# A change to a kernel

A Trainium2 kernel in Tile. Each change is traced through the code before it is run; then its result is given, and at the end why.

## The inputs

From the reference program:

~~~python
D_MODEL = 1024
BATCH = 1
SEQ = 256
DEPTH = 2
N_EVEN = (DEPTH + 1) // 2
N_ODD = DEPTH // 2
RMS_EPS = 1e-6
GDN_HEADS = 4
GDN_DK = 128
GDN_DV = 128
GDN_QK_W = GDN_HEADS * GDN_DK
GDN_V_W = GDN_HEADS * GDN_DV
GDN_CONV = 4
GDN_CHUNK = 64
POOL_WINDOWS = (2, 4, 8, 16)
POOL_GROUPS = len(POOL_WINDOWS)
POOL_GROUP_W = 128
POOL_W = POOL_GROUPS * POOL_GROUP_W
EVEN_QKV = 2 * GDN_QK_W + GDN_V_W
EVEN_IN = EVEN_QKV + GDN_V_W + 2 * GDN_HEADS + POOL_W
EVEN_OUT = GDN_V_W + POOL_W
DIL_PATTERNS = ((128, 1), (512, 4), (2048, 16))
ATT_GROUPS = len(DIL_PATTERNS)
ATT_HEADS = 8
ATT_DH = 128
ATT_W = ATT_HEADS * ATT_DH
ODD_IN = ATT_GROUPS * 3 * ATT_W
ATT_BLOCK = 128
D_FF = 2816
FFN_CONV = 3
GRID_W = 64
CTX_LEN = 256
Q_BLOCK = 128
EPS = 1e-6
ROPE_THETA = 10000.0
A_HEADS = 6
A_KV_HEADS = 2
A_GROUP = A_HEADS // A_KV_HEADS
A_HEAD_DIM = 128
A_Q_WIDTH = A_HEADS * A_HEAD_DIM
A_KV_WIDTH = A_KV_HEADS * A_HEAD_DIM
B_GROUPS = 4
B_GROUP_DIM = 64
C_HEADS = 8
C_QK_DIM = 64
def setup_inputs(seed=0):
    out = dict(first_inputs(seed))
    for name, value in second_inputs(seed + 1).items():
        if name != "x":
            out[name + "_2"] = value
    return out
def setup_inputs(seed=0):
    import zlib
    import numpy as np
    out = dict(_drawn_inputs(seed))
    spreads = {}
    factors = {'norm_mix': 4.188,
     'norm_ffn': 3.589,
     'gdn_norm': 7.6,
     'att_q_norm': 8.0,
     'att_k_norm': 8.0,
     'ffn_conv_b': 8.0,
     'c_lambda_q2_2': 8.0,
     'c_lambda_k2_2': 8.0,
     'b_ada_2': 3.149,
     'a_q_gain_2': 8.0,
     'a_k_gain_2': 8.0,
     'b_gain_2': 4.051,
     'w_group_2': 3.149,
     'b_group_2': 8.0,
     'w_router_2': 3.728,
     'b_router_2': 7.594,
     'w_gate_2': 2.824}
    for name, (base, spread) in spreads.items():
        noise = np.random.default_rng([zlib.crc32(name.encode()), seed]).standard_normal(out[name].shape)
        drawn = base * np.exp(spread * noise) if base else spread * noise
        out[name] = jnp.asarray(drawn.astype(out[name].dtype))
    for name, factor in factors.items():
        out[name] = (out[name] * factor).astype(out[name].dtype)
    return out
~~~

## The kernel

This version passes the check below. Parts that the changes do not touch are left out, as marked.

~~~python
import math
from contextlib import ExitStack
import numpy as np
import concourse.bass as bass
import concourse.tile as tile
from concourse import mybir
from concourse._compat import with_exitstack
F32 = mybir.dt.float32
F32R = mybir.dt.float32r
I32 = mybir.dt.int32
AF = mybir.ActivationFunctionType
ALU = mybir.AluOpType
AX = mybir.AxisListType
PSUM = bass.MemoryType.PSUM
DRAM = bass.MemoryType.DRAM
P = 128
D = 1024
KT = 8
T = 256
# ... lines 20 to 25 stand in the diff
LAM_INIT = 0.8 - 0.6 * math.exp(-0.3)
def _vec_layout():
    cols, at = {}, 0
    for name, n in (("c", 8), ("c2", 8), ("cc", 8), ("ada_b", 96), ("b_ada", 96), ("norm_mix", 16),
                    ("norm_ffn", 16), ("final", 8), ("gconv", 48), ("gdn_norm", 1), ("pool_scale", 4),
                    ("aq", 1), ("ak", 1), ("fconv", 132), ("fconvb", 44), ("a_q2", 1), ("a_k2", 1),
                    ("head_gain", 1), ("lam", 4), ("alog", 4), ("dtb", 4), ("rbias", 40)):
        cols[name] = (at, at + n)
        at += n
    return cols, at
VEC, NVEC = _vec_layout()
_CONSTS = (("ident", 128), ("triu", 128), ("striu", 128), ("iota", 128), ("iota4", 4), ("iota16", 16),
# ... lines 38 to 43 left out
    out, at = {}, 0
# ... lines 45 to 48 left out
def _rope_consts(dim):
# ... lines 50 to 68 left out
    return np.kron(np.eye(n, dtype=np.float32), rot).T.copy(), np.tile(cos, (n, 1)), np.tile(sin, (n, 1))
def _constants():
    i = np.arange(P)
    c = {
        "ident": np.eye(P),
# ... lines 74 to 83 left out
        same = (i[:, None] // (2 * b)) == (i[None, :] // (2 * b))
# ... lines 85 to 90 left out
    for qb, nk, name in ((0, 128, "rel0"), (1, 256, "rel1")):
        r = np.zeros((P, 3, nk), np.float32)
        qi = qb * P + i[:, None]
# ... lines 94 to 113 left out
def _chunks(w, kt, cw):
    k, n = w.shape
    nk, nc = k // (P * kt), n // cw
    a = w.reshape(nk, kt, P, nc, cw).transpose(3, 0, 2, 1, 4)
    return np.ascontiguousarray(a).reshape(nc * nk, P, kt * cw)
def _fm(v):
    return v.reshape(-1, P).T
def prepare(inputs):
# ... lines 122 to 154 left out
    qk = np.ascontiguousarray(w[:, :, :2].transpose(0, 3, 2, 1, 4)).reshape(D, 8 * 768)
    out["od_qk"] = _chunks(qk, KT, 256)
# ... lines 157 to 163 left out
    out["o2_q"] = _chunks(np.ascontiguousarray(w[:, :1024]), KT, 256)
    out["o2_k"] = _chunks(np.ascontiguousarray(w[:, 1024:2048]), KT, 256)
    out["o2_v"] = _chunks(np.ascontiguousarray(w[:, 2048:]), KT, 256)
    out["o2_out"] = _chunks(x["w_out_odd_2"][0], KT, 256)
    for l in range(2):
# ... lines 169 to 171 left out
        for n, kt, nk, cw in (("w_gate_2", 4, 2, 512), ("w_up_2", 4, 2, 512), ("w_down_2", 2, 2, 1024)):
            a = x[n][l].reshape(NE, nk, kt, P, cw).transpose(0, 1, 3, 2, 4).reshape(NE, nk, P, kt * cw)
            parts.append(a)
# ... lines 175 to 177 left out
def kernel_body(ctx: ExitStack, tc: tile.TileContext, a: dict, out: bass.AP, dbg: dict):
    nc = tc.nc
    s_, g_, t_ = nc.scalar, nc.gpsimd, nc.tensor
# ... lines 181 to 196 left out
    v_ = Fenced(nc.vector)
    q_ = Fenced(nc.sync)
    cp = ctx.enter_context(tc.tile_pool(name="cp", bufs=1))
    sm = ctx.enter_context(tc.tile_pool(name="sm", bufs=4))
# ... lines 201 to 203 left out
    def nm(s):
        uid[0] += 1
        return f"{s}_{uid[0]}"
    def psum(tag="acc"):
        return ps.tile([P, 512], F32, tag=tag, name=nm(tag), bufs={"acc": 2, "sc": 2, "tr": 4}[tag])
# ... lines 209 to 214 left out
    C = {k: kb[:, s:e] for k, (s, e) in lay.items()}
    vec = cp.tile([P, NVEC], F32, name="vec")
    nc.sync.dma_start(vec, a["vecs"])
    V = {k: vec[:, s:e] for k, (s, e) in VEC.items()}
    ident = C["ident"]
# ... lines 220 to 230 left out
    W = {"raw": ctx.enter_context(tc.tile_pool(name="wr", bufs=4)),
         "hi": ctx.enter_context(tc.tile_pool(name="wh", bufs=3))}
# ... lines 233 to 236 left out
        raw = W[pool].tile([P, 2048], F32, tag="raw", name=nm("raw"))
# ... lines 238 to 240 left out
        raw, e = re
        hi = W[pool].tile([P, 2048], F32R, tag="hi", name=nm("hi"))
# ... lines 243 to 249 left out
        def add(self, *srcs):
            self.seq += srcs
# ... lines 252 to 262 left out
    ws_ = Stream()
    fetch = ws_.get
    def split_small(pool, name, src, n):
        raw = pool.tile([P, n], F32, name=nm(name))
        nc.sync.dma_start(raw, src)
        hi = pool.tile([P, n], F32R, name=nm(name + "h"))
        lo = pool.tile([P, n], F32R, name=nm(name + "l"))
        s_.copy(hi, raw)
        v_.tensor_tensor(lo, raw, hi.bitcast(F32), op=ALU.subtract)
        return hi, lo
    def mm3(o, lh, ll, rh, rl, first, last):
        t_.matmul(o, lh, rh, start=first, stop=False)
        t_.matmul(o, lh, rl, start=False, stop=False)
        t_.matmul(o, ll, rh, start=False, stop=last)
    def block_fm(o, wh, wl, b, cw, kt, xh, xl, k0=0, first=True, last=True,
                 order=None):
        wh3 = wh.rearrange("p (k c) -> p k c", c=cw)
        wl3 = wl.rearrange("p (k c) -> p k c", c=cw)
        for i, k in enumerate(order or range(kt)):
            mm3(o, wh3[:, k, b * P:(b + 1) * P], wl3[:, k, b * P:(b + 1) * P], xh[:, k0 + k, :], xl[:, k0 + k, :],
                first and i == 0, last and i == kt - 1)
# ... lines 284 to 290 left out
    class Ada:
# ... lines 292 to 305 left out
        def flush(self):
            for i, sl in self.pending:
                v_.tensor_tensor(self.mods[i][:, sl], self.mods[i][:, sl], self.bias[:, sl], op=ALU.add)
            self.pending = []
        def step(self):
# ... lines 311 to 317 left out
            for b in range(2):
                m = 2 * self.at + b
                w = raw[:, b, :]
                for i in act:
                    col = self.mods[i][:, m:m + 1]
                    if i == 0:
                        o = w if len(act) == 1 else W["ada1"].tile([P, D], F32, tag="junk", name=nm("junk"))
                        v_.scalar_tensor_tensor(o, w, 1.0, self.rows[i], op0=ALU.mult, op1=ALU.mult, accum_out=col)
                    else:
                        g_.tensor_tensor(w, w, self.rows[i], op=ALU.mult)
                        s_.activation(w, w, AF.Copy, accum_out=col)
            self.flush()
            if self.at % 4 == 3:
                self.pending = [(i, slice(self.at // 4 * 8, self.at // 4 * 8 + 8)) for i in act]
# ... lines 332 to 336 left out
    def pump(n=1):
        for _ in range(n):
# ... lines 339 to 342 left out
    def pump_until(i, at=24):
        while adas[i].at < at:
# ... lines 345 to 347 left out
    class Side:
        width = 1
        def __init__(self):
            self.gens, self.turn = [], 0
        def add(self, g):
            self.gens.append(g)
        def tick(self, n=1):
            for _ in range(n):
                if not self.gens:
                    return
                self.turn += 1
                g = self.gens[self.turn % min(self.width, len(self.gens))]
                if next(g, self) is self:
                    self.gens.remove(g)
        def drain(self):
            while self.gens:
                self.tick()
    side = Side()
    def mod(i, which, c):
        return adas[i].mods[which][:, c * 8:(c + 1) * 8]
    def one_plus(sc, gain=None):
        t = cp.tile([P, KT], F32, name=nm("mA"))
        if gain is None:
            v_.tensor_scalar(t, sc, 1.0, None, op0=ALU.add)
        else:
            v_.scalar_tensor_tensor(t, sc, 1.0, gain, op0=ALU.add, op1=ALU.mult)
        return t
    def rsqrt(src, n, scale, eps):
        vv = sm.tile([P, 16], F32, tag="rs_v", name=nm("rsv"))[:, :n]
        hh = sm.tile([P, 16], F32, tag="rs_h", name=nm("rsh"))[:, :n]
        yi = sm.tile([P, 16], I32, tag="rs_y", name=nm("rsy"), bufs=8)[:, :n]
        tt = sm.tile([P, 16], F32, tag="rs_t", name=nm("rst"))[:, :n]
        pp = sm.tile([P, 16], F32, tag="rs_p", name=nm("rsp"))[:, :n]
        v_.tensor_scalar(vv, src, scale, eps, op0=ALU.mult, op1=ALU.add)
        v_.tensor_scalar(yi, vv.bitcast(I32), -0.5, float(0x5F3759DF), op0=ALU.mult, op1=ALU.add)
        v_.tensor_scalar(hh, vv, -0.5, None, op0=ALU.mult)
        y = yi.bitcast(F32)
        v_.tensor_tensor(tt, y, y, op=ALU.mult)
        v_.tensor_tensor(tt, tt, hh, op=ALU.mult)
        v_.scalar_tensor_tensor(y, tt, 1.5, y, op0=ALU.add, op1=ALU.mult)
        v_.tensor_tensor(tt, y, y, op=ALU.mult)
        v_.tensor_tensor(tt, tt, vv, op=ALU.mult)
        v_.tensor_scalar(pp, tt, 0.375, -1.25, op0=ALU.mult, op1=ALU.add)
        v_.tensor_tensor(tt, tt, pp, op=ALU.mult)
# ... lines 392 to 394 left out
    nq = ctx.enter_context(tc.tile_pool(name="nq", bufs=3))
    class Norm:
# ... lines 397 to 409 left out
        def finish(self):
            y = rsqrt(self.st[:, 0:2], 2, 1.0 / D, 1e-6)
            self.row = psum("tr")
            for tb in range(2):
                bcast_cols(self.row[:, tb * P:(tb + 1) * P], y[:, tb:tb + 1])
            return self
    def norm_f32(nrm, A, B, h):
        row = nrm.finish().row
        for k in range(KT):
            v_.scalar_tensor_tensor(h[:, k, :], nrm.x[:, k, :], A[:, k:k + 1], row[:, :T], op0=ALU.mult, op1=ALU.mult)
            s_.activation(h[:, k, :], h[:, k, :], AF.Identity, bias=B[:, k:k + 1])
    def norm_mod(nrm, A, B, hh, hl):
        row = nrm.finish().row
        tmps = {}
        for k in range(KT + 1):
            if k < KT:
                tmps[k] = nq.tile([P, T], F32, tag="ntmp", name=nm("ntmp"))
                v_.scalar_tensor_tensor(tmps[k], nrm.x[:, k, :], A[:, k:k + 1], row[:, :T], op0=ALU.mult, op1=ALU.mult)
                s_.activation(hh[:, k, :], tmps[k], AF.Identity, bias=B[:, k:k + 1])
            if k > 0:
                v_.scalar_tensor_tensor(hl[:, k - 1, :], tmps.pop(k - 1), B[:, k - 1:k], hh[:, k - 1, :].bitcast(F32),
                                        op0=ALU.add, op1=ALU.subtract)
    def hilo(hi, lo, src):
        s_.copy(hi, src)
        v_.tensor_tensor(lo, src, hi.bitcast(F32), op=ALU.subtract)
    def proj_add(cat_h, cat_l, streams, each=None, order=None):
        nt = cat_h.shape[-1]
        for j in range(4):
            wh, wl = fetch()
            for b in range(2):
                o = psum("sc" if b else "acc")
                block_fm(o[:, :nt], wh, wl, b, 256, KT, cat_h, cat_l, order=order)
                m = 2 * j + b
                for x, g, t0, nrm in streams:
                    v_.scalar_tensor_tensor(x[:, m, :], o[:, t0:t0 + T], g[:, m:m + 1], x[:, m, :], op0=ALU.mult,
# ... lines 445 to 448 left out
    ws_.add(*[a["ev_in"][j] for j in range(10)], *[a["ev_out"][j] for j in range(4)])
    def add_ffn(l):
        ws_.add(*[a[f"up{l}"][j] for j in range(22)], *[a[f"down{l}"][j] for j in range(16)])
    add_ffn(0)
    for h in range(8):
        ws_.add(*[a["od_qk"][3 * h + j] for j in range(3)], *[a["od_v"][2 * h + j] for j in range(2)])
    ws_.add(*[a["od_out"][j] for j in range(4)])
    add_ffn(1)
    ws_.add(a["e2_qk"][0], a["e2_vf"][0], a["e2_qk"][1], a["e2_qk"][2], a["e2_vf"][1], a["e2_qk"][3],
            *[a["e2_out"][j] for j in range(4)])
    dyn = {}
    def add_moe(l, n_static):
        n = NE + n_static
        def src(j, i):
            return a[f"moe{l}"][j, i] if j < NE else (lambda: dyn[(l, j - NE)](i))
        for j in range(n + 1):
            if j < n:
                ws_.add(*[src(j, i) for i in range(4)])
            if j > 0:
                ws_.add(*[src(j - 1, i) for i in range(4, 6)])
# ... lines 469 to 476 stand in the diff
        print("ADA", tag, [q.at for q in adas])
    first_norm = Norm(xT).all().finish()
    bst = ExitStack()
    bap = bst.enter_context(tc.tile_pool(name="bap", bufs=1, side="right"))
    bah, bal = split_small(bap, "ba", a["ev_ba"], 64)
    pump_until(0, 8)
    pw = bap.tile([P, 4, P], F32, name="pw")
    nc.scalar.dma_start(pw.rearrange("p g c -> p (g c)"), a["pool_w"])
    with ExitStack() as st:
        eo = st.enter_context(tc.tile_pool(name="eo", bufs=1))
# ... lines 487 to 490 left out
        ep = st3.enter_context(tc.tile_pool(name="ep", bufs=1))
        hh = ep.tile([P, KT, T], F32R, name="e_hh")
        hl = ep.tile([P, KT, T], F32R, name="e_hl")
        A = one_plus(mod(0, 0, 1), V["norm_mix"][:, 0:8])
        norm_mod(first_norm, A, mod(0, 0, 0), hh, hl)
# ... lines 496 to 505 left out
        def gates():
            o = psum("sc")
            for k in range(KT):
                mm3(o[:8, :T], bah[:, k * 8:(k + 1) * 8], bal[:, k * 8:(k + 1) * 8], hh[:, k, :], hl[:, k, :], k == 0,
                    k == KT - 1)
            baF = ep.tile([8, T], F32, name="baF")
            s_.copy(baF, o[:8, :T])
            pt = psum("tr")
            for tb in range(2):
                t_.transpose(pt[:, tb * 8:tb * 8 + 8], baF[:, tb * P:(tb + 1) * P], ident[:8, :8])
            yield
            ba = ep.tile([P, 2, 8], F32, name="ba")
            v_.tensor_copy(ba.rearrange("p a b -> p (a b)"), pt[:, :16])
            s_.activation(beta, ba[:, :, 0:4], AF.Exp, scale=-1.0)
# ... lines 520 to 523 left out
            s_.activation(sp, sp, AF.Exp, scale=-1.0)
            s_.activation(sp, sp, AF.Ln, bias=1.0)
            ea = ep.tile([P, 4], F32, name="ea")
            s_.activation(ea, V["alog"], AF.Exp)
            yield
            v_.tensor_scalar(beta, beta, 1.0, None, op0=ALU.add)
            v_.reciprocal(beta, beta)
# ... lines 531 to 537 left out
            yield
            v_.tensor_copy(gc.rearrange("p a b -> p (a b)"), pt[:, :12])
            v_.tensor_tensor(kd, gc[:, 2, :], gc[:, 0, :], op=ALU.subtract)
            s_.activation(kd, kd, AF.Exp)
            s_.activation(neg1, gc[:, 1, :], AF.Exp)
            yield
            v_.tensor_scalar(neg1, neg1, -1.0, None, op0=ALU.mult)
        def pooling():
            prev = pf
            for lv in range(4):
# ... lines 548 to 554 left out
                g_.tensor_tensor(pf[:, lv, :], mean, pf[:, lv, :], op=ALU.subtract)
# ... lines 556 to 559 left out
        def w2k(name, tag, bufs=1):
# ... lines 561 to 565 left out
        def mm4(lhs, rhs, tag="sc"):
# ... lines 567 to 570 left out
        def tr4(src):
            o = psum("tr")
            for h in range(4):
                t_.transpose(o[:, h * P:(h + 1) * P], src(h), ident)
            return o
        def gdn():
            y = rsqrt(stq[:, 0:16], 16, 1.0, 1e-6)
            yq = sm.tile([P, 16], F32, name=nm("yq"))
            v_.tensor_scalar(yq[:, 0:8], y[:, 0:8], GDN_SCALE, None, op0=ALU.mult)
            v_.tensor_copy(yq[:, 8:16], y[:, 8:16])
            for m in range(4, 12, 2):
# ... lines 582 to 585 left out
                yield
# ... lines 587 to 589 left out
            for n in range(2):
                tsl = slice(n * P, (n + 1) * P)
# ... lines 592 to 597 left out
                kk = mm4(lambda h: qkv[:, 4 + h, tsl], lambda h: qkv[:, 4 + h, tsl])
                qk = mm4(lambda h: qkv[:, 4 + h, tsl], lambda h: qkv[:, h, tsl])
                yield
                for h in range(4):
                    v_.tensor_scalar(DT[:, h, :], row[:, h * P:(h + 1) * P], gc[:, n, h:h + 1], 0.0, op0=ALU.subtract,
                                     op1=ALU.min)
                if n == 1:
                    s_.activation(flat(eg), row, AF.Exp)
                s_.activation(DT, DT, AF.Exp)
                yield
# ... lines 608 to 610 left out
                v_.tensor_tensor(IT[:, n], blocks(qk), DT, op=ALU.mult)
            R = [w2k("R", f"R{n}") for n in range(2)]
            Tm = [w2k("T", f"T{n}") for n in range(2)]
            def masked(lv, n):
                X = w2k("X", f"X{n}", 2)
                g_.tensor_tensor(X, LT[:, n], masks[:, lv:lv + 1, :].to_broadcast([P, 4, P]), op=ALU.mult)
                return X
            Xn = [masked(0, n) for n in range(2)]
            yield
            for n in range(2):
                v_.scalar_tensor_tensor(R[n], Xn[n], -1.0, ident[:, None, :].to_broadcast([P, 4, P]), op0=ALU.mult,
                                        op1=ALU.add)
                s_.copy(flat(Tm[n]), tr4(lambda h: R[n][:, h, :]))
            Xn = [masked(1, n) for n in range(2)]
            yield
            for lv in range(1, 7):
                X = Xn
# ... lines 628 to 630 left out
                for n in range(2):
                    py = mm4(lambda h: X[n][:, h, :], lambda h: Tm[n][:, h, :], "tr")
                    Y.append(w2k("Y", f"Y{n}"))
                    s_.copy(flat(Y[n]), py)
                yield
# ... lines 636 to 642 left out
            def vt(n, h):
# ... lines 644 to 677 left out
        for j in range(10):
            wh, wl = fetch()
# ... lines 680 to 711 left out
        ep = st.enter_context(tc.tile_pool(name="ez", bufs=1))
        cath = ep.tile([P, KT, T], F32R, name="e_cath")
        catl = ep.tile([P, KT, T], F32R, name="e_catl")
# ... lines 715 to 721 left out
        for g in range(0, 4, 2):
# ... lines 723 to 725 left out
            for i in range(2):
                sc, oi = V["pool_scale"][:, g + i:g + i + 1], o[:, i * T:(i + 1) * T]
# ... lines 728 to 741 left out
        proj_add(cath, catl, [(xT, mod(0, 0, 2), 0, nrm)], each=lambda j: pump(j % 2))
# ... lines 743 to 746 left out
    def ffn(l, nrm, ups, downs, each=None):
        with ExitStack() as st:
            fp = st.enter_context(tc.tile_pool(name=f"fp{l}", bufs=1))
            ah = fp.tile([P, 22, T], F32R, name=f"f_ah{l}")
            al = fp.tile([P, 22, T], F32R, name=f"f_al{l}")
            hh = fp.tile([P, KT, T], F32R, name=f"f_hh{l}")
            hl = fp.tile([P, KT, T], F32R, name=f"f_hl{l}")
# ... lines 754 to 757 left out
            for j in range(22):
                wh, wl = fetch()
# ... lines 760 to 767 left out
                s_.activation(gt, og[:, :T], AF.Identity, scale=cw[:, b0 + 44 + j:b0 + 45 + j],
                              bias=cb[:, l * 22 + j:l * 22 + j + 1])
# ... lines 770 to 775 left out
                at = fp.tile([P, T], F32, tag="at", name=nm("at"), bufs=2)
# ... lines 777 to 781 left out
            for m in range(8):
                o = psum()
                for half in range(2):
                    wh, wl = fetch()
# ... lines 786 to 794 left out
    with ExitStack() as st:
        op_ = st.enter_context(tc.tile_pool(name="odp", bufs=1))
        K = load_consts(op_, "k_att", _ACONSTS)
        hh = op_.tile([P, KT, T], F32R, name="d_hh")
        hl = op_.tile([P, KT, T], F32R, name="d_hl")
        cath = op_.tile([P, KT, T], F32R, name="d_cath")
        catl = op_.tile([P, KT, T], F32R, name="d_catl")
# ... lines 802 to 806 left out
        def attend(h, qk, vv, stp):
# ... lines 808 to 817 left out
            def scores(qb):
                nk = (qb + 1) * P
                sps = [psum("sc"), psum("sc") if qb else None]
                out = []
                for g in range(3):
                    i, j = (0, g) if qb == 0 else divmod(g, 2)
                    o = sps[i][:, j * nk:(j + 1) * nk]
                    t_.matmul(o, qk[:, g, qb * P:(qb + 1) * P], qk[:, 3 + g, :nk], start=True, stop=True)
                    out.append(o)
                return out
            def soft(qb, sps):
                nk = (qb + 1) * P
                sc = op_.tile([P, 3, T], F32, tag="s_sc", name=nm("sc"), bufs=2)[:, :, :nk]
                for g in range(3):
                    v_.scalar_tensor_tensor(sc[:, g, :], sps[g], rq[:, g * 2 + qb:g * 2 + qb + 1], rel[qb][:, g, :],
                                            op0=ALU.mult, op1=ALU.add)
                mx = sm.tile([P, 1], F32, tag="mx", name=nm("mx"))
                v_.tensor_reduce(mx, sc, AX.XY, ALU.max)
                v_.tensor_scalar(mx, mx, -slope, None, op0=ALU.mult)
                pe = op_.tile([P, 3, T], F32, tag="s_pe", name=nm("pe"), bufs=2)[:, :, :nk]
                ls = sm.tile([P, 1], F32, tag="ls", name=nm("ls"))
                s_.activation(pe, sc, AF.Exp, scale=slope, bias=mx, accum_out=ls)
                return pe, ls
            def turn(qb, pe, ls):
                v_.reciprocal(ls, ls)
                v_.tensor_scalar(pe, pe, ls, None, op0=ALU.mult)
                pT = op_.tile([P, 6, P], F32, tag="s_pT", name=nm("pT"), bufs=2)
                for i0 in range(0, 3 * (qb + 1), 3):
                    tr = psum("tr")
                    for i in range(i0, i0 + 3):
                        g, kb_ = divmod(i, qb + 1)
                        t_.transpose(tr[:, (i - i0) * P:(i - i0 + 1) * P], pe[:, g, kb_ * P:(kb_ + 1) * P], ident)
                    s_.copy(pT[:, i0:i0 + 3, :].rearrange("p a b -> p (a b)"), tr[:, :3 * P])
                return pT
            def values(qb, pT):
                oT = psum("tr")
                nblk = 3 * (qb + 1)
                for i in range(nblk):
                    g, kb_ = divmod(i, qb + 1)
                    t_.matmul(oT[:, :P], vv[:, kb_, g, :], pT[:, i, :], start=(i == 0), stop=(i == nblk - 1))
                return oT
# ... lines 859 to 861 left out
            s0 = scores(0)
            yield
            p0 = soft(0, s0)
            yield
            s1 = scores(1)
            t0 = turn(0, *p0)
            yield
            p1 = soft(1, s1)
            o0 = values(0, t0)
            yield
            t1 = turn(1, *p1)
# ... lines 873 to 877 left out
        for h in range(8):
            qk = op_.tile([P, 6, T], F32, tag="qk", name=nm("qk"), bufs=2)
            vv = op_.tile([P, 2, 3, P], F32, tag="vv", name=nm("vv"), bufs=2)
            stp = psum("tr")
            for j in range(3):
                wh, wl = fetch()
# ... lines 884 to 896 left out
            for i in range(2):
                wh, wl = fetch()
                w3h = wh.rearrange("p (k c) -> p k c", c=384)
                w3l = wl.rearrange("p (k c) -> p k c", c=384)
                for tb in range(2):
                    for k in range(4):
                        kt = i * 4 + k
                        tsl = slice(tb * P, (tb + 1) * P)
# ... lines 905 to 909 left out
            side.drain()
            side.add(attend(h, qk, vv, stp))
        side.drain()
# ... lines 913 to 919 left out
    hp = cst.enter_context(tc.tile_pool(name="e2x", bufs=1, side="right"))
# ... lines 921 to 927 left out
    with ExitStack() as st:
        qp = st.enter_context(tc.tile_pool(name="e2p", bufs=1))
        cat = qp.tile([P, KT, 2 * T], F32, name="q_cat")
        hp = cst.enter_context(tc.tile_pool(name="e2h", bufs=1, side="right"))
# ... lines 932 to 934 left out
        hp = st2.enter_context(tc.tile_pool(name="e2k", bufs=1))
# ... lines 936 to 941 left out
        vt = hp.tile([P, 4, 256], F32, name="q_v")
        gf = cat[:, 6:8, :].rearrange("p m (b c) -> p m b c", b=4)
        def w2k(name):
            return hp.tile([P, 2 * T], F32, tag="w2k", name=nm(name), bufs=4)
# ... lines 946 to 963 left out
            u = hp.tile([P, T], F32, tag="ru", name=nm("ru"), bufs=2)
# ... lines 965 to 967 left out
        def keys(b, o):
            hg = cat[:, 6 + b, :]
# ... lines 970 to 1007 left out
        def query(h, o):
            hg = cat[:, h, :]
# ... lines 1010 to 1017 left out
        def unit(h, hg, rq, blocks):
            kv, n = h // 3, len(blocks)
            sp_ = psum("sc")
            nk = blocks[0][2]
            for i, (tb, k0, _) in enumerate(blocks):
                t_.matmul(sp_[:, i * nk:(i + 1) * nk], hg[:, tb * P:(tb + 1) * P], kk[:, kv, k0:k0 + nk], start=True,
                          stop=True)
            yield
            pe = w2k("pe")
            mx = sm.tile([P, 2], F32, tag="mx2", name=nm("mx"))
            ls = sm.tile([P, 2], F32, tag="ls2", name=nm("ls"))
            tb0 = blocks[0][0]
            v_.tensor_reduce(mx[:, :n], sp_.rearrange("p (n k) -> p n k", n=n), AX.X, ALU.max)
            v_.scalar_tensor_tensor(mx[:, :n], mx[:, :n], -1.0, rq[:, tb0:tb0 + n], op0=ALU.mult, op1=ALU.mult)
            for i in range(n):
                s_.activation(pe[:, i * nk:(i + 1) * nk], sp_[:, i * nk:(i + 1) * nk], AF.Exp,
                              scale=rq[:, tb0 + i:tb0 + i + 1], bias=mx[:, i:i + 1], accum_out=ls[:, i:i + 1])
            yield
            v_.reciprocal(ls[:, :n], ls[:, :n])
            for i in range(n):
                v_.tensor_scalar(pe[:, i * nk:(i + 1) * nk], pe[:, i * nk:(i + 1) * nk], ls[:, i:i + 1], None,
                                 op0=ALU.mult)
            tr = psum("tr")
            for i in range(4):
                t_.transpose(tr[:, i * P:(i + 1) * P], pe[:, i * P:(i + 1) * P], ident)
            pT = hp.tile([P, 4, P], F32, tag="pT", name=nm("pT"), bufs=4)
            s_.copy(pT.rearrange("p a b -> p (a b)"), tr)
            yield
            oT = psum("tr")
            nkb = nk // P
            for i, (tb, k0, _) in enumerate(blocks):
                for kb_ in range(nkb):
                    t_.matmul(oT[:, i * P:(i + 1) * P], vt[:, k0 // P + kb_, kv * P:(kv + 1) * P], pT[:, i * nkb + kb_, :],
                              start=(kb_ == 0), stop=(kb_ == nkb - 1))
            s_.copy(cat[:, h, tb0 * P:(tb0 + n) * P], oT[:, :n * P])
        def tok_proj(evac):
            wh, wl = fetch()
            w3h = wh.rearrange("p (k c) -> p k c", c=256)
            w3l = wl.rearrange("p (k c) -> p k c", c=256)
            for tb in (2, 3, 0, 1):
                xh, xl = (hhc, hlc) if tb > 1 else (hhl, hll)
                o = psum()
                tsl = slice(tb % 2 * P, (tb % 2 + 1) * P)
# ... lines 1061 to 1064 left out
        side.width = 4
        wh, wl = fetch()
# ... lines 1067 to 1072 left out
        for j in range(3):
            wh, wl = fetch()
# ... lines 1075 to 1085 left out
        qp = cst.enter_context(tc.tile_pool(name="e2c", bufs=1, side="right"))
        cath = qp.tile([P, KT, 2 * T], F32R, name="q_cath")
        catl = qp.tile([P, KT, 2 * T], F32R, name="q_catl")
        side.drain()
# ... lines 1090 to 1104 left out
    def moe(l, streams):
# ... lines 1106 to 1123 left out
        with ExitStack() as rs:
# ... lines 1125 to 1128 left out
            for i, (nrm, A, B, g) in enumerate(streams):
# ... lines 1130 to 1136 left out
                for tb in range(2):
# ... lines 1138 to 1143 left out
                    r0 = i * T + tb * P
# ... lines 1145 to 1258 left out
            for c in range(1, TB):
# ... lines 1260 to 1262 left out
                tt(ok, ok, nov, ALU.subtract)
# ... lines 1264 to 1269 left out
            for j in range(NV):
                pick = rp.tile([P, 4, nov_n], F32, tag="pick", name=nm("pick"), bufs=2)
                v_.scalar_tensor_tensor(pick, pos3, float(j), tab3, op0=ALU.is_equal, op1=ALU.mult)
                v_.tensor_reduce(otab[:, :, j], pick, AX.X, ALU.add)
# ... lines 1274 to 1277 left out
        wk = xs_.enter_context(tc.tile_pool(name=f"wk{l}", bufs=1))
# ... lines 1279 to 1282 left out
        def transpose_in(xg):
            xh = wk.tile([P, KT, P], F32R, tag="xh", name=nm("xh"), bufs=2)
            xl = wk.tile([P, KT, P], F32R, tag="xl", name=nm("xl"), bufs=2)
            for k4 in range(0, KT, 4):
                tr = psum("tr")
                for k in range(k4, k4 + 4):
                    t_.transpose(tr[:, (k - k4) * P:(k - k4 + 1) * P], xg[:, k * P:(k + 1) * P], ident)
                sl = slice(k4, k4 + 4)
                hilo(xh[:, sl, :].rearrange("p a b -> p (a b)"), xl[:, sl, :].rearrange("p a b -> p (a b)"), tr)
            return xh, xl
        def up_proj(xin, get):
            o = psum()
            for i in range(2):
                w = get()
                w3h = w[0].rearrange("p (k c) -> p k c", c=512)
                w3l = w[1].rearrange("p (k c) -> p k c", c=512)
                for k in range(4):
                    kt = 4 * i + k
                    mm3(o, xin[0][:, kt, :], xin[1][:, kt, :], w3h[:, k, :], w3l[:, k, :], kt == 0, kt == 7)
# ... lines 1302 to 1307 left out
        def act_t(sg):
            tr = psum("tr")
            for k in range(4):
                t_.transpose(tr[:, k * P:(k + 1) * P], sg[:, k * P:(k + 1) * P], ident)
            ah = wk.tile([P, 4, P], F32R, tag="ah", name=nm("ah"), bufs=2)
            al = wk.tile([P, 4, P], F32R, tag="al", name=nm("al"), bufs=2)
            hilo(ah.rearrange("p a b -> p (a b)"), al.rearrange("p a b -> p (a b)"), tr)
            return ah, al
        def down_proj(act, get, gcol, scol):
            ob = wk.tile([P, D], F32, tag="ob", name=nm("ob"), bufs=2)
            po = [psum("sc"), psum("sc")]
            for i in range(2):
                w = get()
                w3h = w[0].rearrange("p (k c) -> p k c", c=1024)
                w3l = w[1].rearrange("p (k c) -> p k c", c=1024)
                for half in range(2):
                    c0 = half * 512
                    for k in range(2):
                        kt = 2 * i + k
                        mm3(po[half], act[0][:, kt, :], act[1][:, kt, :], w3h[:, k, c0:c0 + 512],
                            w3l[:, k, c0:c0 + 512], kt == 0, kt == 3)
            for half in range(2):
                s_.activation(ob[:, half * 512:(half + 1) * 512], po[half], AF.Copy, scale=gcol)
# ... lines 1331 to 1335 left out
        tiles = [dict(g=idx[:, 0, e:e + 1], s=idx[:, 1, e:e + 1], w=gate[:, e:e + 1]) for e in range(NE)]
        for j in range(n_static):
            tiles.append(dict(g=oidx[:, 0, j:j + 1], s=oidx[:, 1, j:j + 1], w=ogate[:, j:j + 1]))
# ... lines 1339 to 1343 left out
        for j in range(n + 1):
            t = tiles[j] if j < n else None
            p = tiles[j - 1] if j > 0 else None
            if t is not None:
                pg = up_proj(t["xin"], fetch)
            if p is not None:
                p["act"] = act_t(p["sg"])
            if t is not None:
                pu = up_proj(t["xin"], fetch)
# ... lines 1353 to 1357 left out
            if p is not None:
                down_proj(p["act"], fetch, p["w"], p["s"])
        W["loop"] = xs_.enter_context(tc.tile_pool(name=f"lp{l}", bufs=1))
# ... lines 1361 to 1376 left out
        xs_.close()
        wk = ms.enter_context(tc.tile_pool(name=f"yk{l}", bufs=1))
        yys = []
        for b in range(TB):
            yys.append(wk.tile([P, 2, D], F32, name=nm("yy")))
# ... lines 1382 to 1387 left out
        for i, (nrm, A, B, g) in enumerate(streams):
            x = nrm.x
            new = Norm(x)
            for k2 in range(0, KT, 2):
                o = psum("sc" if k2 % 4 else "acc").rearrange("p (a b t) -> p a b t", a=2, b=2)
                for k in range(2):
                    for tb in range(2):
                        t_.transpose(o[:, k, tb, :], yys[2 * i + tb][:, 0, (k2 + k) * P:(k2 + k + 1) * P], ident)
# ... lines 1396 to 1398 left out
                                            x[:, kk_, :], op0=ALU.mult, op1=ALU.add)
                    new.feed(kk_)
            out_norms.append(new)
        ms.close()
        return out_norms
    nrmx, nrmc = moe(0, [(nrmx, one_plus(mod(2, 0, 4)), mod(2, 0, 3), mod(2, 0, 5)),
                      (nrmc, one_plus(mod(2, 1, 4)), mod(2, 1, 3), mod(2, 1, 5))])
    dump("x_moe0", xT.rearrange("p k t -> p (k t)"))
    dump("c_moe0", ctxT.rearrange("p k t -> p (k t)"))
# ... lines 1408 to 1415 stand in the diff
        hl = hp.tile([P, KT, 2 * T], F32R, name="o_hl")
        norm_mod(nrmx, one_plus(mod(3, 0, 1)), mod(3, 0, 0), hh[:, :, :T], hl[:, :, :T])
        norm_mod(nrmc, one_plus(mod(3, 1, 1)), mod(3, 1, 0), hh[:, :, T:], hl[:, :, T:])
        lam2 = dp.tile([P, 2], F32, name="lam2")
        lv = V["lam"].rearrange("p (a b) -> p a b", b=2)
        v_.tensor_tensor(lam2, lv[:, :, 0], lv[:, :, 1], op=ALU.mult)
        pt = psum("tr")
        t_.matmul(pt[:, 0:2], ones, lam2, start=True, stop=True)
        el = dp.tile([P, 2], F32, name="el")
        s_.activation(el, pt[:, 0:2], AF.Exp)
        nlam = dp.tile([P, 1], F32, name="nlam")
        v_.scalar_tensor_tensor(nlam, el[:, 1:2], LAM_INIT, el[:, 0:1], op0=ALU.subtract, op1=ALU.subtract)
# ... lines 1428 to 1492 stand in the diff
            v_.tensor_scalar(sq, sq, -2.0 ** 60, None, op0=ALU.max)
            v_.tensor_tensor(sq, sq, sq, op=ALU.mult)
            v_.tensor_reduce(ssq, sq, AX.X, ALU.add)
            fin = sm.tile([P, 2], F32, tag="fin", name=nm("fin"))
            v_.tensor_scalar(fin, ssq, 2.0 ** 64, 2.0 ** -32, op0=ALU.is_lt, op1=ALU.mult)
# ... lines 1498 to 1541 stand in the diff
    for k in range(KT):
        v_.scalar_tensor_tensor(xT[:, k, :], xT[:, k, :], V["final"][:, k:k + 1], row[:, :T], op0=ALU.mult,
                                op1=ALU.mult)
        if k % 2:
            nc.sync.dma_start(out[:, (k - 1) * T:(k + 1) * T], xT[:, k - 1:k + 1, :].rearrange("p k t -> p (k t)"))
GDN_SCALE = 128.0 ** -0.5
def build(arrays, dbg_shapes=None):
    import concourse.bacc as _bacc
    import concourse.tile as _tile
    nc = _bacc.Bacc("TRN2", target_bir_lowering=False, num_devices=1)
# ... lines 1552 to 1565 left out
~~~

## The check

Each version is built for the chip and then run in the instruction-level simulator with its race detector on. The run must end, and the outputs must be finite and agree with the reference within bounds. A version can fail by a data race, a semaphore race, a deadlock, NaN or inf, wrong values, a read of memory that it has not written, or a refusal by the build. The simulator fills memory that was never written with NaN and refuses most reads of bytes that still belong to an earlier tile. Tile gives a tile its slot at its first write; tiles of one tag take their slots in the order in which the code first writes them, while other ready work may be reordered; a deadlock over slots is found when the kernel is built.

## Change 1, to the kernel above

~~~diff
--- before.py
+++ after.py
@@ -20,6 +20,9 @@
 NE = 16
 FENCE = 0
 LATER = 50
+O2 = (("q", 0), ("k", 0), ("q", 1), ("k", 1), ("v", 0), ("q", 2), ("k", 2), ("v", 1), ("q", 3), ("k", 3), ("v", 2),
+      ("v", 3))
+O2T = (2, 3)
 EXTRA = 1
 E2P = (1, 1, 1, 3)
 BIG = 1.0e30
@@ -469,8 +472,8 @@
     STATIC = (3, 2)
     add_moe(0, STATIC[0])
     ws_.stop()
-    for j in range(4):
-        ws_.add(a["o2_q"][j], a["o2_k"][j], a["o2_v"][j])
+    for what, j in O2:
+        ws_.add(a["o2_" + what][j])
     ws_.add(*[a["o2_out"][j] for j in range(4)])
     add_moe(1, STATIC[1])
     def where(tag):
@@ -1408,8 +1411,6 @@
     with ExitStack() as st:
         dp = st.enter_context(tc.tile_pool(name="o2k", bufs=1))
         K = load_consts(dp, "k_odd", _OCONSTS)
-        cath = dp.tile([P, KT, T], F32R, name="o_cath")
-        catl = dp.tile([P, KT, T], F32R, name="o_catl")
         hst = ExitStack()
         hp = hst.enter_context(tc.tile_pool(name="o2h", bufs=1, side="right"))
         hh = hp.tile([P, KT, 2 * T], F32R, name="o_hh")
@@ -1428,65 +1429,62 @@
         hg = sm.tile([P, 1], F32, name="hg")
         v_.tensor_scalar(hg, V["head_gain"], 1.0 - LAM_INIT, None, op0=ALU.mult)
         vt = dp.tile([P, 4, D], F32, name="o_v")
-        def attend(h, qk):
+        qks = dp.tile([P, 8, 3 * T], F32, name="o_qk")
+        done = [0] * 8
+        turns = [0]
+        def attend(h):
+            qk = qks[:, h, :]
             pr = psum("tr")
             t_.matmul(pr, K["rot_c"], qk[:, :2 * T], start=True, stop=True)
             yield
             two = qk[:, :2 * T].rearrange("p (a b) -> p a b", a=2)
-            u = dp.tile([P, 2, T], F32, tag="ru", name=nm("ru"), bufs=1)
+            u = dp.tile([P, 2 * T], F32, tag="pe0", name=nm("ru"), bufs=3)
+            u = u.rearrange("p (a b) -> p a b", a=2)
             v_.tensor_tensor(u, pr.rearrange("p (a b) -> p a b", a=2), K["sin_c"][:, None, :].to_broadcast([P, 2, T]),
                              op=ALU.mult)
             v_.tensor_tensor(two, two, K["cos_c"][:, None, :].to_broadcast([P, 2, T]), op=ALU.mult)
             v_.tensor_tensor(two, two, u, op=ALU.add)
-            def scores(qb):
-                out = []
-                for m in range(2):
-                    sp_ = psum("sc")
-                    r0 = 64 * m
-                    t_.matmul(sp_, qk[r0:r0 + 64, qb * P:(qb + 1) * P], qk[r0:r0 + 64, T:], start=True, stop=True)
-                    out.append(sp_)
-                return out
-            def soft(sps):
-                mx = sm.tile([P, 2], F32, tag="mx2", name=nm("mx"))
-                ls = sm.tile([P, 2], F32, tag="ls2", name=nm("ls"))
-                pes = [dp.tile([P, 512], F32, tag=f"pe{m}", name=nm("pe"), bufs=2) for m in range(2)]
-                for m in range(2):
-                    v_.tensor_reduce(mx[:, m:m + 1], sps[m], AX.X, ALU.max)
-                v_.tensor_scalar(mx, mx, -0.125, None, op0=ALU.mult)
-                for m in range(2):
-                    s_.activation(pes[m], sps[m], AF.Exp, scale=0.125, bias=mx[:, m:m + 1], accum_out=ls[:, m:m + 1])
-                return pes, ls
-            def turn(pes, ls):
-                v_.reciprocal(ls, ls)
-                v_.tensor_tensor(ls[:, 1:2], ls[:, 1:2], nlam, op=ALU.mult)
-                v_.tensor_scalar(pes[0], pes[0], ls[:, 0:1], None, op0=ALU.mult)
-                v_.scalar_tensor_tensor(pes[0], pes[1], ls[:, 1:2], pes[0], op0=ALU.mult, op1=ALU.add)
-                tr = psum("tr")
-                for kb_ in range(4):
-                    t_.transpose(tr[:, kb_ * P:(kb_ + 1) * P], pes[0][:, kb_ * P:(kb_ + 1) * P], ident)
-                pT = dp.tile([P, 4, P], F32, tag="pT3", name=nm("pT"), bufs=2)
-                s_.copy(pT.rearrange("p a b -> p (a b)"), tr)
-                return pT
-            oS = dp.tile([P, 2, P], F32, tag="oS", name=nm("oS"), bufs=2)
-            def values(qb, pT):
-                o = psum("tr")
-                for kb_ in range(4):
-                    t_.matmul(o[:, :P], pT[:, kb_, :], vt[:, kb_, h * P:(h + 1) * P], start=(kb_ == 0),
-                              stop=(kb_ == 3))
-                s_.copy(oS[:, qb, :], o[:, :P])
-            s0 = scores(0)
-            yield
-            p0 = soft(s0)
-            s1 = scores(1)
-            yield
-            t0 = turn(*p0)
-            p1 = soft(s1)
-            yield
-            values(0, t0)
-            t1 = turn(*p1)
-            yield
-            values(1, t1)
-            yield
+            oS = dp.tile([P, 2, P], F32, tag="oS", name=nm("oS"), bufs=3)
+            for qb in range(2):
+                side.add(unit(h, qb, qk, oS))
+        def unit(h, qb, qk, oS):
+            turns[0] += 1
+            sps = []
+            for m in range(2):
+                sp_ = psum(("sc", "tr")[turns[0] % 2])
+                r0 = 64 * m
+                t_.matmul(sp_, qk[r0:r0 + 64, qb * P:(qb + 1) * P], qk[r0:r0 + 64, T:], start=True, stop=True)
+                sps.append(sp_)
+            yield
+            mx = sm.tile([P, 2], F32, tag="mx2", name=nm("mx"))
+            ls = sm.tile([P, 2], F32, tag="ls2", name=nm("ls"))
+            pes = [dp.tile([P, 512], F32, tag=f"pe{m}", name=nm("pe"), bufs=3 - m) for m in range(2)]
+            for m in range(2):
+                v_.tensor_reduce(mx[:, m:m + 1], sps[m], AX.X, ALU.max)
+            v_.tensor_scalar(mx, mx, -0.125, None, op0=ALU.mult)
+            for m in range(2):
+                s_.activation(pes[m], sps[m], AF.Exp, scale=0.125, bias=mx[:, m:m + 1], accum_out=ls[:, m:m + 1])
+            yield
+            v_.reciprocal(ls, ls)
+            v_.tensor_tensor(ls[:, 1:2], ls[:, 1:2], nlam, op=ALU.mult)
+            v_.tensor_scalar(pes[0], pes[0], ls[:, 0:1], None, op0=ALU.mult)
+            v_.scalar_tensor_tensor(pes[0], pes[1], ls[:, 1:2], pes[0], op0=ALU.mult, op1=ALU.add)
+            tr = psum("tr")
+            for kb_ in range(4):
+                t_.transpose(tr[:, kb_ * P:(kb_ + 1) * P], pes[0][:, kb_ * P:(kb_ + 1) * P], ident)
+            pT = dp.tile([P, 4, P], F32, tag="pT3", name=nm("pT"), bufs=2)
+            s_.copy(pT.rearrange("p a b -> p (a b)"), tr)
+            yield
+            while not ready[h // 2]:
+                yield
+            o = psum("tr")
+            for kb_ in range(4):
+                t_.matmul(o[:, :P], pT[:, kb_, :], vt[:, kb_, h * P:(h + 1) * P], start=(kb_ == 0), stop=(kb_ == 3))
+            s_.copy(oS[:, qb, :], o[:, :P])
+            done[h] += 1
+            if done[h] == 2:
+                side.add(finish(h, qk, oS))
+        def finish(h, qk, oS):
             sq = dp.tile([P, 2, P], F32, tag="osq", name=nm("osq"), bufs=1)
             ssq = sm.tile([P, 2], F32, tag="ssq", name=nm("ssq"))
             v_.tensor_scalar(sq, oS, 2.0 ** -32, 2.0 ** 60, op0=ALU.mult, op1=ALU.min)
@@ -1498,44 +1496,48 @@
             v_.tensor_scalar(ssq, ssq, 2.0 ** 64, None, op0=ALU.min)
             y = rsqrt(ssq, 2, 1.0 / P, 1e-6 * 2.0 ** -64)
             v_.tensor_tensor(fin, y, fin, op=ALU.mult)
+            yield
             o = psum("tr")
             for qb in range(2):
                 v_.tensor_scalar(oS[:, qb, :], oS[:, qb, :], fin[:, qb:qb + 1], None, op0=ALU.mult)
                 t_.transpose(o[:, qb * P:(qb + 1) * P], oS[:, qb, :], ident)
-            s_.activation(cath[:, h, :], o[:, :T], AF.Copy, scale=hg)
-            yield
-            v_.scalar_tensor_tensor(catl[:, h, :], o[:, :T], hg, cath[:, h, :].bitcast(F32), op0=ALU.mult,
-                                    op1=ALU.subtract)
-        side.width = 2
-        for j in range(4):
-            qks = [dp.tile([P, 3 * T], F32, tag="qk", name=nm("qk"), bufs=4) for _ in range(2)]
-            for part in range(2):
-                wh, wl = fetch()
-                for b in range(2):
+            s_.activation(qk[:, :T], o[:, :T], AF.Copy, scale=hg)
+        side.width = 4
+        ready = [False] * 4
+        for what, j in O2:
+            wh, wl = fetch()
+            if what == "v":
+                w3h = wh.rearrange("p (k c) -> p k c", c=256)
+                w3l = wl.rearrange("p (k c) -> p k c", c=256)
+                for tb in range(4):
                     o = psum()
-                    if part == 0:
-                        block_fm(o[:, :T], wh, wl, b, 256, KT, hh[:, :, :T], hl[:, :, :T])
-                        s_.copy(qks[b][:, :T], o[:, :T])
-                    else:
-                        block_fm(o, wh, wl, b, 256, KT, hh, hl)
-                        s_.copy(qks[b][:, T:], o)
-                    side.tick(2)
+                    tsl = slice(tb * P, (tb + 1) * P)
+                    for kt in range(KT):
+                        mm3(o[:, :256], hh[:, kt, tsl], hl[:, kt, tsl], w3h[:, kt, :], w3l[:, kt, :], kt == 0, kt == 7)
+                    s_.copy(vt[:, tb, j * 256:(j + 1) * 256], o[:, :256])
+                    side.tick(O2T[0])
+                ready[j] = True
+                continue
             for b in range(2):
-                side.add(attend(2 * j + b, qks[b]))
-            wh, wl = fetch()
-            w3h = wh.rearrange("p (k c) -> p k c", c=256)
-            w3l = wl.rearrange("p (k c) -> p k c", c=256)
-            for tb in range(4):
                 o = psum()
-                tsl = slice(tb * P, (tb + 1) * P)
-                for kt in range(KT):
-                    mm3(o[:, :256], hh[:, kt, tsl], hl[:, kt, tsl], w3h[:, kt, :], w3l[:, kt, :], kt == 0, kt == 7)
-                s_.copy(vt[:, tb, j * 256:(j + 1) * 256], o[:, :256])
-                side.tick(1)
+                if what == "q":
+                    block_fm(o[:, :T], wh, wl, b, 256, KT, hh[:, :, :T], hl[:, :, :T])
+                    s_.copy(qks[:, 2 * j + b, :T], o[:, :T])
+                else:
+                    block_fm(o, wh, wl, b, 256, KT, hh, hl)
+                    s_.copy(qks[:, 2 * j + b, T:], o)
+                    side.add(attend(2 * j + b))
+                side.tick(O2T[1])
         hst.close()
+        hp = hst.enter_context(tc.tile_pool(name="o2c", bufs=1, side="right"))
+        cath = hp.tile([P, KT, T], F32R, name="o_cath")
+        catl = hp.tile([P, KT, T], F32R, name="o_catl")
         side.drain()
+        for h in range(8):
+            hilo(cath[:, h, :], catl[:, h, :], qks[:, h, :T])
         nrm = Norm(xT)
         proj_add(cath, catl, [(xT, mod(3, 0, 2), 0, nrm)])
+        hst.close()
     dump("x_mix3", xT.rearrange("p k t -> p (k t)"))
     nrm, = moe(1, [(nrm, one_plus(mod(3, 0, 4)), mod(3, 0, 3), mod(3, 0, 5))])
     row = nrm.finish().row
~~~

### Trace

1. Hunks in order.
- Constants `O2` (12 weight blocks) and `O2T = (2, 3)` are added.
- `ws_.add` now follows `O2`.
- `cath`/`catl` leave pool `o2k`.
- `qk` (4 buffers) becomes one tile, `qks` `[P, 8, 768]`.
- `attend` is split into `attend`, `unit` and `finish`. `ru` moves to tag `pe0` (3 buffers), `pe1` keeps 2, `oS` goes to 3, and `pT3` keeps 2. Score banks alternate between `sc` and `tr`.
- `finish` writes `qk[:, :T]`. The loop follows `O2`, with `side.width = 4` and flags `ready`.
- Pool `o2c` opens on the right after `hst.close()`. `hilo` fills `cath`/`catl`, and a second `hst.close()` follows.

2. Does the stream match its consumer? `for what, j in O2: ws_.add(a["o2_" + what][j])` and the later `for what, j in O2: wh, wl = fetch()` walk the same tuple. All of q0..3, k0..3 and v0..3 appear once each. Each block is 8 x 256 = 2048 columns, as before.

3. Space. `qks` adds 24 KiB per partition. `cath`/`catl` remove 16, the `qk` tag 12 and `ru` 2. `pe0` adds 2 and `oS` adds 1. The sum is -3 KiB. `o2c` takes 16 KiB where `o2h` gave back 32. No overflow arises here.

4. Who writes `qks` before it is read? `s_.copy(qks[:, 2 * j + b, :T], ...)` comes from q_j, and the `T:` copy from k_j is printed just before `side.add(attend(2 * j + b))`. In `O2` every q_j precedes k_j, so each byte has a writer. `finish` overwrites `qk[:, :T]` only after `done[h] == 2`, so after both units' score matmuls in code order, and Tile orders the write behind those reads. `hilo` reads after `side.drain()`. The arithmetic is unchanged: hg times the transpose, rounded, then the remainder.

5. Is V read early? `unit` reads `vt[:, kb_, h * P:...]`, and block j writes columns 256j..256j+255, which are heads 2j and 2j+1. `while not ready[h // 2]: yield` holds the read until all four `tb` copies are in the code. No unwritten read follows.

6. Operands: the vector engine takes at most one PSUM tensor input in `u = pr * sin_c`. `s_.activation(qk[:, :T], o[:, :T], AF.Copy, scale=hg)` reads PSUM and writes SBUF. Both are legal under the Trainium skill's PSUM page. Each accumulation group of several matmuls in `unit` and in the projections starts with `start=True` in its own tile, so no other open group's bits are lost.

7. Small tags. `mx2`, `ls2`, `ssq` and `fin` have 4 buffers, and at most 4 generators run at once. `osq` lives inside one step. These hold.

8. Question: can `pT3` with two buffers survive the `ready` wait? A unit writes `pT` in its third step, then yields until V is in, so `pT` is live across that wait. Four units can stand in the window. The third and fourth `pT` must then wait for earlier `values` matmuls, which come later in the code. Reordering can rescue this only if the order of another tag does not forbid it, and `values` takes `o = psum("tr")`.

9. Run to V0. Call the turn before the first tick s; its value rests on left-out generators. q0 ticks find no generator. k0, q1 and k1 give 18 ticks, and v0 gives 8 before `ready[0] = True`. With s = 0:
- t1 and t2 run attend(0), and t3 runs u01 scores.
- t4 u01 soft, t5 attend(1), t6 u00 scores, t7 u01 `pT`, t8 attend(1) ends. The list is [u00, u01, u10, u11].
- t10 u10 scores, t11 u11 scores, t12 u00 soft, t14 u10 soft, t15 u11 soft.
- t16 u00 `pT`, t18 u10 `pT`, t19 u11 `pT`. t20 to t26 spin on `ready`.

The order of first writes in `pT3` is u01, u00, u10, u11. Slots go to u01 and u00. u10 and u11 each hold a `tr` bank with their transposes, waiting to be copied.

10. After v0, t27 has 27 % 4 = 3, so u11 reaches `o = psum("tr")` first. Its first write is a matmul reading u11's `pT`, which needs two `pT3` releases. Only the values of u01 and u00 can give the first ones, and their `o` tiles stand later in tag `tr`. Tiles of one tag are first written in code order, so those matmuls may not go ahead of u11's. u11's `o` waits for `pT`, `pT` waits for u00/u01 values, and those wait for u11's `o`. Two free `tr` banks do not help, because the order is what blocks.

11. Does the start turn matter? At t26 all four window places hold these units for each s tried.
- s = 3: t27 picks index 2, which is u10, the third `pT`, with nothing released. The same cycle forms.
- s = 2: t27 picks u01, which is sound. The list becomes [u00, u10, u11, a2], and t28 picks index 2, u11, the fourth `pT`. It needs a second release, whose `o` is later. The same cycle forms.
- s = 1: t27 picks u00, t28 picks u10 (which takes u00's slot), t31 picks u01 and t35 picks u11. This goes through.

So three residues of four close the cycle. The turn equals the count of all earlier generator steps. Eight odd heads and the four-step units add multiples of 4, but the steps of `gdn`, `gates`, `query` and `keys` are partly left out, so s cannot be fixed here.

12. Later trips for s = 1: heads 2 and 3 reach `pT` near the end of v1 (t44, t47), and t48 and t51 read them. u31 and u30 write at t56 and t59 and read at t60 and t63. Heads 4 and 5 meet V2 at t67. At most two `pT` wait at once there, so that schedule continues. `pe1` holds three live tiles at times, but the vector step that frees it needs no bank.

13. Other places: `sc` is over-requested when two even units have both written scores, but soft on the older one frees it without a new bank. `oS` may see a fourth head, and pending `finish` steps free it. The new right-hand pool reuses `o2h` bytes after its matmuls, which Tile's releases order.

14. Weighing: values, bounds, space and operand rules hold on the printed lines. The one fault followed to an end is the slot cycle between `pT3` (2 buffers) and `tr` order after the `ready` wait, met at build time for three start turns of four. One start turn escapes, and tuned constants such as `O2T` leave that open. The forecast is a deadlock over slots.

Verdict before the run: it deadlocks (chance of passing: 40 in 100).

### Result

The version deadlocked.

~~~text
DeadlockException: Deadlock detected!
Tile pT_2585_16008 (needed by I-16009, InstTensorCopy from kernel.py::1476) is waiting for a slot of tag 'pT3' of pool 'o2k' (bufs=2); all of that tag's slots are held by pT_2559_15844, pT_2582_15971.
Tile hi_2840_17397 (needed by I-17399, InstTensorCopy from kernel.py::247) is waiting for a slot of tag 'hi' of pool 'wh' (bufs=3); all of that tag's slots are held by hi_2688_16632, hi_2713_16802, hi_2833_17331.
Tile raw_2934_17927 (needed by I-17928, InstDMACopy from kernel.py::190) is waiting for a slot of tag 'raw' of pool 'wr' (bufs=4); all of that tag's slots are held by raw_2839_17395, raw_2846_17461, raw_2853_17527, raw_2931_17909.
If the tiles on a line above must be live at the same time, raise bufs= for their tag or give some of them another tag.
  line 1564, in kernel: nc = build(arrays)
  line 1558, in build: with _tile.TileContext(nc, schedule_with_timeline_sim=True) as tc:
~~~

## Trying a fix

Steps 8 to 10 found it: pT_2559 and pT_2582 fill `pT3`, pT_2585 waits at the copy on line 1476; the `hi` and `raw` waits follow. Two generators in the window match its two slots. Queued `finish` generators would pile up `oS`, so each runs inside its unit.

~~~diff
--- before.py
+++ after.py
@@ -1484,5 +1484,5 @@
             done[h] += 1
             if done[h] == 2:
-                side.add(finish(h, qk, oS))
+                yield from finish(h, qk, oS)
         def finish(h, qk, oS):
             sq = dp.tile([P, 2, P], F32, tag="osq", name=nm("osq"), bufs=1)
@@ -1503,5 +1503,5 @@
                 t_.transpose(o[:, qb * P:(qb + 1) * P], oS[:, qb, :], ident)
             s_.activation(qk[:, :T], o[:, :T], AF.Copy, scale=hg)
-        side.width = 4
+        side.width = 2
         ready = [False] * 4
         for what, j in O2:
~~~

With two generators open, at most two `pT3`, two `pe1` and three `pe0` tiles are live in code order, and score pairs alternate between `sc` and `tr`. Inline `finish` frees `oS` before later heads need a fourth. Code order then fits every printed tag, at no added space. The risk is a second fault in left-out lines or in the pool `o2c`, which the build had not yet reached. Chance of passing: 88 in 100.

The patched version passed the check.

The run confirms that this schedule builds and gives right values in the simulator; the patched version was not run on a chip. It cures the fault, since two generators open at once hold at most the two `pT3` slots. It gives up the change's `side.width = 4` and the separate turn of `finish`. No run tried `side.width = 2` without `yield from finish(h, qk, oS)`, so the `oS` pile-up which that line guards against is argued, not proven.

## Why change 1 failed

The deciding rule is the one stated under The check: tiles of one tag are first written in code order, so a unit's `o = psum("tr")` that still waits for its `pT` blocks older units' `o` tiles printed after it. The message names only the `pT3` side of this cycle; the `tr` side is read from the code.

Before the change one `attend` printed `values(0, t0)` ahead of `turn(*p1)`, so it held one `pT` at a time, waited on no flag, and `side.width = 2` kept the total at two.

On a chip. The build stops while the instructions are being ordered, so no program exists and nothing reaches a chip.

The trace in hindsight. The forecast was right. Steps 8 and 10 decided it, and they hold, as does case s = 2 of step 11. Step 11 is wrong to conclude that three residues of four close the cycle. While the list has three generators the pick is `self.turn % 3`, so the schedule depends on s modulo 12. By the same count s = 6 gets past V0, because u11 fills its `pT` before u10, and s = 5 closes the cycle for the same reason.

Step 11's start turn rested on left-out generators, but the ids fit its case s = 2: from `pT_2582_15971` to `pT_2585_16008` there is room for one copy, one 24-matmul projection with its copy, and one transpose step. At s = 2 the third and fourth `pT`, u10's at t20 and u11's at t21, have only v0's second projection between them, and u00's is held from t10. So the holders are u00 and u10, u01's slot has been released and the refused tile is u11's, as step 11 says for s = 2. Step 12's s = 1 schedule is not the one the ids show. It also misnames two units: the `pT` writes at t44 and t47 are those of u21 and u20, both of head 2, and not of heads 2 and 3. Step 13 closed the `sc` and `oS` doubts by argument; the message lists neither tag as waiting, and the patched version passed with a narrower window, so it does not test them at width 4.

To carry over. When interleaved generators park on a flag while holding a tile, count how many can park at once against that tag's `bufs`. Then check whether the instruction that frees a slot writes another tag whose code order puts a blocked tile first.
